# A change to a kernel

A Trainium2 kernel in raw Bass. Each change is traced through the code before it is run; then its result is given, and at the end why.

## The inputs

From the reference program:

~~~python
D_MODEL = 1024
BATCH = 1
SEQ = 512
DEPTH = 2
N_A = max(1, DEPTH // 2)
N_B = DEPTH - N_A
HGRN_HEADS = 8
HGRN_DK = D_MODEL // HGRN_HEADS
HGRN_DV = D_MODEL // HGRN_HEADS
HGRN_FDIM = HGRN_HEADS * HGRN_DK
HGRN_CHUNK = 16
SB_HEADS = 8
SB_HEAD_DIM = 128
SB_DIM = SB_HEADS * SB_HEAD_DIM
SB_QBLOCK = 128
PEER_HEADS = 4
PEER_NKEYS = 128
PEER_N = PEER_NKEYS * PEER_NKEYS
PEER_DK = 256
PEER_TOPK = 16
PEER_TOKEN_BLOCK = 128
NORM_EPS = 1e-6
DEPTH_2 = 1
H_A = 4
DK_A = 128
DV_A = 128
W_A = H_A * DV_A
CONV_W = 4
CHUNK = 64
H_B = 4
R_KV = 128
DV_B = 128
W_B = H_B * DV_B
H_IDX = 8
D_IDX = 64
TOPK_MAX = 256
Q_BLOCK = 128
N_BUCKETS = 32
MAX_EXACT = 16
MAX_DIST = 128
EPS = 1e-6
SPLITS = (3 * W_A, W_A, H_A, H_A, H_B * R_KV, R_KV, W_B, H_IDX * D_IDX, D_IDX, H_IDX)
SPLIT_OFFSETS = (3072 // 2, 2048, 2052, 2056, 2568, 2696, 3208, 3720, 3784)
D_IN = 3792
_drawn_inputs = setup_inputs
def setup_inputs(seed=0):
    out = dict(first_inputs(seed))
    for name, value in second_inputs(seed + 1).items():
        if name != "x":
            out[name + "_2"] = value
    return out
def setup_inputs(seed=0):
    import zlib
    import numpy as np
    out = dict(_drawn_inputs(seed))
    spreads = {}
    factors = {'norm_mix_g': 5.547,
     'norm_ffn_g': 11.333,
     'hgrn_lb_logits': 3.596,
     'hgrn_onorm_g': 7.281,
     'kv_ada_b': 5.399,
     'kv_norm_g': 7.911,
     'final_norm_g': 2.695,
     'b_ada_2': 4.402,
     'g_gdn_2': 27.914,
     'g_kv_2': 8.0,
     'rel_bias_2': 2.828,
     'g_post_2': 10.834}
    for name, (base, spread) in spreads.items():
        noise = np.random.default_rng([zlib.crc32(name.encode()), seed]).standard_normal(out[name].shape)
        drawn = base * np.exp(spread * noise) if base else spread * noise
        out[name] = __import__('jax').numpy.asarray(drawn.astype(out[name].dtype))
    for name, factor in factors.items():
        out[name] = (out[name] * factor).astype(out[name].dtype)
    return out
~~~

## The kernel

This version passes the check below. Parts that the changes do not touch are left out, as marked.

~~~python
import math
from contextlib import ExitStack
import numpy as np
import concourse.bass as bass
from concourse import mybir
P = 128
D = 1024
S = 512
NB = S // P
KT = D // P
NK = 128
NSLOT = 64
# ... lines 13 to 28 left out
ADD, SUB, MUL, MAX = ALU.add, ALU.subtract, ALU.mult, ALU.max
SH1, SC1, G1, SH2, SC2, G2 = range(6)
LAYER1, MKV, MA2, NVEC = 6, 12, 14, 17
# ... lines 32 to 34 left out
    blocks = {}
    def add(name, a):
        blocks[name] = np.ascontiguousarray(np.broadcast_to(a, (P, a.shape[1])), dtype=np.float32)
# ... lines 38 to 74 left out
    return np.concatenate(list(blocks.values()), axis=1), at
# ... lines 76 to 91 left out
class Engine:
    def __init__(self):
        self.queue, self.work = [], 0
    def wait(self, sem, n=None):
        n = sem.n if n is None else n
        assert n <= sem.n, "a wait for what is not queued yet"
        if n > 0:
            self.queue.append(lambda e: e.wait_ge(sem.handle, n))
    def do(self, fn, inc=None, by=1):
# ... lines 101 to 118 left out
class Vector(Engine):
# ... lines 120 to 122 left out
    def tt(self, out, a, b, op, inc=None):
        return self.op(lambda e: e.tensor_tensor(out, a, b, op), columns(out), inc)
    def ts(self, out, a, s, op, inc=None):
        return self.op(lambda e: e.tensor_scalar(out, a, s, None, op), columns(out) // 2, inc)
    def ts2(self, out, a, s1, op0, s2, op1, inc=None):
        return self.op(lambda e: e.tensor_scalar(out, a, s1, s2, op0, op1), columns(out) // 2, inc)
    def stt(self, out, a, s, b, op0, op1, inc=None):
        return self.op(lambda e: e.scalar_tensor_tensor(out, a, s, b, op0, op1), columns(out), inc)
    def dot(self, out, a, b, acc, inc=None):
        return self.op(lambda e: e.tensor_tensor_reduce(
            out=out, in0=a, in1=b, scale=1.0, scalar=0.0, op0=MUL, op1=ADD, accum_out=acc), columns(a), inc)
    def copy(self, out, a, inc=None):
        return self.op(lambda e: e.tensor_copy(out, a), columns(out) // 2, inc)
    def reduce(self, out, a, op, inc=None):
        return self.op(lambda e: e.tensor_reduce(out, a, AX_X, op), columns(a), inc)
    def recip(self, out, a, inc=None):
        return self.op(lambda e: e.reciprocal(out, a), columns(a), inc)
    def zero(self, out, inc=None):
        return self.op(lambda e: e.memset(out, 0.0), columns(out) // 2, inc)
    def pick(self, out, mask, a, inc=None):
        return self.op(lambda e: e.copy_predicated(out, mask, a), columns(out), inc)
    def max8(self, out, a, inc=None):
        return self.op(lambda e: e.max(out, a), columns(a), inc)
    def index8(self, out, m, a, inc=None):
        return self.op(lambda e: e.max_index(out, m, a), columns(a), inc)
    def strike(self, out, m, a, v, inc=None):
        return self.op(lambda e: e.match_replace(out, m, a, v), columns(a), inc)
class Scalar(Engine):
# ... lines 151 to 153 left out
    def act(self, out, a, func, scale=1.0, bias=0.0, accum=None, inc=None):
        if func in (ACT.Exp, ACT.Ln) and self.table != "exp and ln":
            nc = self.nc
            self.table = "exp and ln"
            self.do(lambda e: e.add_instruction(mybir.InstLoadActFuncSet(
                name=nc.get_next_instruction_name(), act_func_set_id=6, ins=[], outs=[])))
        elif func in (ACT.Gelu, ACT.Silu, ACT.Sigmoid):
            self.table = func
        if accum is None:
            return self.do(lambda e: e.activation(out, a, func, scale=scale, bias=bias), inc)
        return self.do(lambda e: e.activation(out, a, func, scale=scale, bias=bias, accum_out=accum), inc)
    def copy(self, out, a, scale=1.0, inc=None):
        return self.act(out, a, ACT.Copy, scale=scale, inc=inc)
class Tensor(Engine):
    def mm(self, out, lhsT, rhs, start, stop, inc=None):
        self.work += max(64, columns(out))
        return self.do(lambda e: e.matmul(out, lhsT, rhs, start=start, stop=stop, skip_group_check=True), inc)
    def turn(self, out, a, ident, inc=None):
# ... lines 172 to 175 left out
        self.mem, self.off, self.n = mem, off, n
# ... lines 177 to 179 left out
    def c(self, o, n):
        assert o + n <= self.n
        return self.mem[:, self.off + o:self.off + o + n]
# ... lines 183 to 186 left out
    def part(self, o, n):
        assert o + n <= self.n
        return Tile(self.mem, self.off + o, n)
class Lane:
    def __init__(self, banks, full):
        self.banks, self.full, self.end = banks, full, []
class Kernel:
    def __init__(self, nc, ctx, io):
# ... lines 195 to 197 left out
        self.V, self.A, self.T = Vector(), Scalar(nc), Tensor()
        self.G, self.L = Loader(), Loader()
        self.bank = [ctx.enter_context(nc.psum_tensor(f"ps{k}", [P, 512], F32)) for k in range(8)]
        self.M = Lane([4, 5, 6, 7], sem("mix_full"))
        self.K = Lane([2, 3], sem("key_full"))
# ... lines 203 to 210 left out
        self.s_wdone = sem("wdone")
# ... lines 212 to 214 left out
        self.s_proj, self.s_gate = sem("proj"), sem("fgate")
        self.s_cols1, self.s_row = sem("cols1"), sem("row")
        self.s_k1, self.s_lf, self.s_ex, self.s_kd, self.s_qd, self.s_kt, self.s_lev, self.s_sc, self.s_state, \
            self.s_og = (sem(n) for n in ("k1", "lf", "ex", "kd", "qd", "kt", "lev", "sc", "state", "og"))
        self.s_res, self.s_hmix, self.s_hend, self.s_fin = (sem(n) for n in ("res", "hmix", "hend", "fin"))
        self.s_rsM, self.s_rsK = sem("rsM"), sem("rsK")
        self.s_hn2, self.s_hT, self.s_qr, self.s_score, self.s_tk, self.s_gexp, self.s_gates, self.s_expert = (
            sem(n) for n in ("hn2", "hT", "qr", "score", "tk", "gexp", "gates", "expert"))
        self.s_dot, self.s_gelu, self.s_wt, self.s_diag, self.s_acc, self.s_vadd, self.s_tail = (
            sem(n) for n in ("dot", "gelu", "wt", "diag", "acc", "vadd", "tail"))
        self.s_dg, self.s_nTa, self.s_nTv, self.s_am, self.s_head, self.s_sp, self.s_spv, self.s_a, self.s_run, \
            self.s_ot = (sem(n) for n in ("dg", "nTa", "nTv", "am", "head", "sp", "spv", "a", "run", "ot"))
        self.s_conv, self.s_y, self.s_sq, self.s_qk, self.s_z = (
            sem(n) for n in ("conv", "y", "sq", "qk", "z"))
        self.s_ga, self.s_gv, self.s_inv, self.s_invT, self.s_xs, self.s_kv, self.s_s2, self.s_oa = (
            sem(n) for n in ("ga", "gv", "inv", "invT", "xs", "kvg", "s2", "oa"))
        self.s_ck, self.s_ckT, self.s_rl, self.s_idx, self.s_lg, self.s_p, self.s_pT, self.s_ob = (
            sem(n) for n in ("ck", "ckT", "rl", "idx", "lg", "pr", "pT", "ob"))
# ... lines 233 to 235 left out
    def place(self, ctx, nc):
        mem = ctx.enter_context(nc.sbuf_tensor("mem", [P, 53208], F32))
# ... lines 238 to 256 left out
        self.hid2, self.wgt2 = [tile(64) for _ in range(2)], [tile(64) for _ in range(2)]
# ... lines 258 to 260 left out
        self.c_era, self.scr = self.sM.part(0, 608), self.sM.part(608, 6080)
# ... lines 262 to 264 left out
        self.wuv, self.carry = tile(512), tile(36)
        self.utiles = [tile(D) for _ in range(4)]
# ... lines 267 to 276 left out
        self.xa, self.xb = big.part(12 * D, 2 * D), big.part(14 * D, 2 * D)
# ... lines 278 to 292 left out
    def small(self, n):
        o = self.nsmall
        self.nsmall += n
        return self.smalls.c(o, n)
# ... lines 297 to 303 left out
        self.L.dma(tile.c(0, o), self.io["consts"][:, lo:lo + o], self.s_consts)
    def col(self, name, k=0, n=None):
        o, w = COLS[name]
# ... lines 307 to 314 stand in the diff
        lane.end = [(sem, sem.n) for sem in sems]
    def weight(self, src, width=P):
        i = self.nw
# ... lines 318 to 323 left out
    def start(self):
        io, A, V, T, L = self.io, self.A, self.V, self.T, self.L
# ... lines 326 to 329 left out
        self.load_consts(self.scr.part(1536, 384), FOR_BIAS)
# ... lines 331 to 334 left out
        A.act(self.cact.ap, self.col("c", 0, 16), ACT.Silu, inc=self.s_cact)
        V.wait(self.s_cact)
        T.wait(self.s_cact)
    def bias_rows(self):
        A, T, L = self.A, self.T, self.L
        rb, onehot = self.col("rel_bias")[0:32], self.const["bucket"][0:32]
        rows = self.scr.part(1920, 4 * 384)
# ... lines 342 to 344 left out
        for h in range(4):
            A.wait(self.K.full, h + 1)
            A.copy(rows.c(h * 384, 384), self.bank[2 + h][:, 0:384], inc=self.s_bias)
# ... lines 348 to 371 left out
        V = self.V
# ... lines 373 to 385 left out
        T = self.T
# ... lines 387 to 392 left out
        V = self.V
# ... lines 394 to 419 left out
        T, A = self.T, self.A
# ... lines 421 to 428 left out
    def rstd(self, src, junk, r, sem, scale=1.0 / D):
        A = self.A
        A.act(junk, src, ACT.Square, accum=r, inc=sem)
        A.wait(sem)
        A.act(r, r, ACT.Ln, scale=scale, bias=self.const["eps"], inc=sem)
        A.wait(sem)
        A.act(r, r, ACT.Exp, scale=-0.5, inc=sem)
    def lower_bounds(self):
        V, A, T = self.V, self.A, self.T
# ... lines 438 to 444 left out
        A.act(e, e, ACT.Exp, inc=self.s_row)
        V.wait(self.s_row)
        V.tt(m, e[:, 0:8], e[:, 8:16], ADD, inc=s)
        V.wait(s)
        V.recip(m, m, inc=s)
# ... lines 450 to 452 left out
        V.ts2(om, lb, -1.0, MUL, 1.0, ADD, inc=s)
        T.wait(s)
        self.lb, self.om = lb, om
    def of_blocks(self, tiles, blocks, o):
        o += tiles[0].off - self.big.off
        return self.big.r(NB, 4 * D)[:, blocks[0]:blocks[0] + len(blocks), o:o + P]
    def hgrn_gain(self):
        V = self.V
        self.a1 = self.small(8)
        V.wait(self.s_mod, SC1 + 1)
        V.stt(self.a1, self.m(SC1), 1.0, self.col("mix_g", 0, 8), ADD, MUL, inc=self.s_am)
        V.wait(self.s_am)
        self.A.wait(self.s_am)
    def hgrn_rows(self, c0, blocks, x, banks, dst, func):
        T, A = self.T, self.A
        n = len(blocks) * P
        xv = x.r(KT, n)
        for c in range(KT):
# ... lines 471 to 480 left out
            A.act(self.of_blocks(dst, blocks, c * P), bank[:, 0:n].rearrange("p (a b) -> p a b", b=P), func,
                  inc=self.s_proj)
    def hgrn_heads(self, c0, blocks, x, banks, dst, gain):
        T, A, V = self.T, self.A, self.V
        n = len(blocks) * P
        xv = x.r(KT, n)
        for c in range(KT):
# ... lines 488 to 492 left out
                     inc=self.s_wdone if kt == KT - 1 else None)
            done = self.s_wdone.n
            yield
# ... lines 496 to 504 stand in the diff
        V.wait(self.s_row)
        for b in blocks:
            V.tt(self.F[b].ap, self.F[b].ap, om.ap, MUL, inc=self.s_gate)
        n = self.s_gate.n - len(blocks)
        for i, b in enumerate(blocks):
            V.wait(self.s_gate, n + i + 1)
            V.tt(self.F[b].ap, self.F[b].ap, lb.ap, ADD, inc=self.s_gate)
    def hgrn_project(self, blocks):
        V, A, T, M = self.V, self.A, self.T, self.M
        self.begin(M)
        X = self.scr
# ... lines 516 to 518 left out
        yield from self.normed_T(blocks, X.part(4 * D, 2 * P), X.part(4 * D + 2 * P, D), [(self.a1, self.m(SH1), x)])
# ... lines 520 to 522 left out
        T.wait(self.s_row)
        A.wait(self.s_gacc, 2 * EARLY)
        yield from self.hgrn_rows(KT, blocks, x, [4, 5], self.F, ACT.Sigmoid)
        self.hgrn_gates(blocks, lb, om)
        yield from self.hgrn_heads(0, blocks, x, [6, 7], self.Q, None)
        self.n_q = self.s_proj.n
        A.wait(self.s_mod, NVEC)
        yield from self.hgrn_rows(2 * KT, blocks, x, [4, 5], self.Vt, ACT.Copy)
        self.n_v = self.s_proj.n
        yield from self.hgrn_heads(3 * KT, blocks, x, [6, 7], self.Gt, self.col("onorm"))
        self.end(M, self.s_proj, self.s_gate)
    def hgrn(self, b):
        V, A, T, M = self.V, self.A, self.T, self.M
        self.begin(M)
        X = self.scr
        k1, ec, en, kl, kt_ = (X.part(k * D, D) for k in range(5))
# ... lines 539 to 541 left out
        bank, full = self.bank, M.full
# ... lines 543 to 549 left out
        V.wait(self.s_gate)
        V.ts2(k1.ap, f.ap, -1.0, MUL, 1.0, ADD, inc=self.s_k1)
        A.wait(self.s_k1)
        A.act(f.ap, f.ap, ACT.Ln, inc=self.s_lf)
# ... lines 554 to 588 left out
        V.tt(q.ap, q.ap, ec.ap, MUL, inc=self.s_qd)
# ... lines 590 to 598 left out
        V.zero(sc.ap, inc=self.s_sc)
# ... lines 600 to 675 left out
        if not last:
            for i in range(2):
                V.wait(full, n_s[i])
                if b == 0:
                    V.copy(self.S0.c(i * 512, 512), bank[4 + i][:, :], inc=self.s_state)
                    continue
                for j in range(4):
                    hd = 4 * i + j
                    s = self.S0.c(hd * P, P)
                    V.stt(s, s, muv[:, hd, 24:25], bank[4 + i][:, j * P:(j + 1) * P], MUL, ADD,
# ... lines 686 to 695 left out
        A.act(sq.ap, sq.ap, ACT.Exp, scale=-0.5, inc=self.s_ex)
        yield
        V.wait(self.s_ex)
        V.wait(self.s_gate)
        V.tt(g.ap, g.ap, sq.ap, MUL, inc=self.s_og)
        V.wait(self.s_og)
        for i in range(2):
            V.tt(g.c(i * 512, 512), bank[6 + i][:, :], g.c(i * 512, 512), MUL, inc=self.s_og)
        self.end(M, self.s_og)
# ... lines 705 to 717 stand in the diff
            bank = self.bank[4 + c % 4]
            T.wait(self.s_res, res0 + c - 3)
            for i, b in enumerate(blocks):
                for kt in range(KT):
                    T.mm(bank[:, i * P:(i + 1) * P], lhs(b, kt), w[:, kt, :], kt == 0 and i == 0, kt == KT - 1,
# ... lines 723 to 728 stand in the diff
            V.tt(tmp, bank[:, 0:n].rearrange("p (a b) -> p a b", a=nb), g1, MUL, inc=self.s_res)
            V.wait(self.s_res)
            V.tt(h[:, :, c * P:(c + 1) * P], h[:, :, c * P:(c + 1) * P], tmp, ADD, inc=self.s_hmix)
        self.end(M, self.s_hmix)
        yield
    def peer_rows(self, layer, lane, banks):
        V, A, T, L = self.V, self.A, self.T, self.L
        o = LAYER1 * layer
        for sem, n in self.K.end:
            L.wait(sem, n)
        L.dma(self.subk.ap, self.io["subk"][layer, :, :], self.s_subk)
        self.begin(lane)
        a2 = self.small(8)
        V.wait(self.s_mod, o + SC2 + 1)
        V.stt(a2, self.m(o + SC2), 1.0, self.col("ffn_g", 8 * layer, 8), ADD, MUL, inc=self.s_cols1)
        T.wait(self.s_cols1)
        A.wait(self.s_hn2)
        self.spread(self.A2, a2, banks, lane.full)
        yield
        T.wait(self.s_row)
        self.spread(self.B2, self.m(o + SH2), banks, lane.full)
        self.end(lane, self.s_row)
        yield
    def peer_gain(self, layer):
        A, T, K = self.A, self.T, self.K
        self.begin(K)
        T.wait(self.s_mod, LAYER1 * layer + G2 + 1)
        A.wait(self.s_hend)
        self.spread(self.G2, self.m(LAYER1 * layer + G2), K.banks, K.full)
        self.end(K, self.s_row)
# ... lines 759 to 769 stand in the diff
            r = self.small(1)
            if 0 < g < 3:
                A.wait(self.s_mod, NVEC)
# ... lines 773 to 778 stand in the diff
            V.tt(x.ap, x.ap, self.B2.ap, ADD, inc=self.s_hn2)
            T.wait(self.s_hn2)
            full = []
# ... lines 782 to 788 left out
            for half in range(2):
                A.wait(K.full, full[half])
                A.copy(hv[:, 4 * half:4 * half + 4, i * P:(i + 1) * P],
# ... lines 792 to 794 left out
        for c in range(KT):
# ... lines 796 to 802 left out
            yield
            A.wait(self.s_wdone, done)
            A.copy(qv[:, c, :], bank[:, 0:n], inc=self.s_qr)
# ... lines 806 to 812 stand in the diff
        qv = qr.r(KT, len(blocks) * P)
        sc, cand = X.part(0, D), X.part(D, D)
        vals, idx, idf = (X.part(2 * D + k * P, P) for k in range(3))
# ... lines 816 to 827 left out
        yield
        for half in range(2):
            A.wait(K.full, n - 1 + half)
# ... lines 831 to 836 stand in the diff
        for hp in range(8):
            V.wait(tk, n[hp])
            n[hp] = V.index8(i16[:, hp, 0:8], v16[:, hp, 0:8], s[:, hp, :], inc=tk)
# ... lines 840 to 853 left out
        n_cand = V.tt(c4, v4[:, :, 0, :].unsqueeze(3).broadcast_to([P, 4, 16, 16]),
                      v4[:, :, 1, :].unsqueeze(2).broadcast_to([P, 4, 16, 16]), ADD, inc=tk)
        V.wait(tk, n_cand - 1)
        n_idf = V.copy(idf.ap, idx.u32, inc=tk)
# ... lines 858 to 878 left out
        V.wait(self.s_hend, g - 2)
        n = V.tt(gv, b4, b4[:, :, 0:1].broadcast_to([P, 4, 16]), SUB, inc=tk)
        A.wait(tk, n)
        A.act(gate.ap, gate.ap, ACT.Exp, inc=self.s_gexp)
        yield
        V.wait(tk, n_flat)
        V.ts(au.u32[:, 0:64], flat.u32, 4, ALU.logical_shift_right, inc=tk)
# ... lines 886 to 902 left out
        V.tt(gv, gv, rs.unsqueeze(2).broadcast_to([P, 4, 16]), MUL, inc=self.s_gates)
# ... lines 904 to 914 left out
        V.stt(e.c(0, 64), e.c(0, 64), float(NK), e.c(64, 64), MUL, ADD, inc=tk)
# ... lines 916 to 924 left out
        V, G = self.V, self.G
# ... lines 926 to 936 left out
    def stream_gelu(self, ev):
        A = self.A
        g, j = divmod(ev, NSLOT)
        if j == 0:
            A.wait(self.s_hend, g - 1)
# ... lines 942 to 944 left out
        V = self.V
# ... lines 946 to 952 left out
        A = self.A
# ... lines 954 to 964 left out
    def stream_add(self, ev):
        V, G, T = self.V, self.G, self.T
# ... lines 967 to 976 left out
        if engine == "T":
            T.wait(self.s_diag, n + 1)
            T.wait(self.s_v[s], 16 * (ev // 4 + 1))
            if j == 0:
                T.wait(self.s_hend, g)
# ... lines 982 to 984 left out
        else:
# ... lines 986 to 988 left out
            if j == 1:
                V.wait(self.s_hend, g)
# ... lines 991 to 994 left out
    def stream_end(self, g):
        V = self.V
# ... lines 997 to 999 left out
        V.wait(self.s_row)
# ... lines 1001 to 1003 left out
        V.tt(acc.ap, acc.ap, self.G2.ap, MUL, inc=self.s_tail)
        V.wait(self.s_tail)
        V.tt(h, h, acc.ap, ADD, inc=self.s_hend)
    def turned(self, blocks, dg, junk):
        V, A, T, M = self.V, self.A, self.T, self.M
        n = len(blocks) * P
        r = self.small(len(blocks))
        for i, b in enumerate(blocks):
            self.rstd(self.h[b].ap, junk.ap, r[:, i:i + 1], self.s_rsM)
            if i < len(blocks) - 1:
                A.wait(self.s_rsM)
        yield
        V.wait(self.s_rsM)
        for i, b in enumerate(blocks):
            V.ts(dg.c(i * P, P), self.const["ident"], r[:, i:i + 1], MUL, inc=self.s_dg)
        T.wait(self.s_dg)
        per = 512 // n
        full = []
        for u in range(KT // per):
            for q in range(per):
                j = u * per + q
                for i, b in enumerate(blocks):
                    last = q == per - 1 and i == len(blocks) - 1
                    f = T.mm(self.bank[4 + u][:, q * n + i * P:q * n + (i + 1) * P], self.h[b].c(j * P, P),
                             dg.c(i * P, P), q == 0 and i == 0, True, inc=M.full if last else None)
            full.append(f)
            if u % 2:
                yield
        return full
    def affine(self, blocks, full, affines):
        V, A, T, M = self.V, self.A, self.T, self.M
        n = len(blocks) * P
        per = 512 // n
        for u, f in enumerate(full):
            (V, A)[u % 2].wait(M.full, f)
            for q in range(per):
                j = u * per + q
                for scale, shift, tile in affines:
                    src, dst = self.bank[4 + u][:, q * n:(q + 1) * n], tile.r(KT, n)[:, j, :]
                    if u % 2 == 0:
                        V.ts2(dst, src, scale[:, j:j + 1], MUL, shift[:, j:j + 1], ADD, inc=self.s_nTv)
                    else:
                        A.act(dst, src, ACT.Identity, scale=scale[:, j:j + 1], bias=shift[:, j:j + 1], inc=self.s_nTa)
            if u % 2:
                yield
        T.wait(self.s_nTv)
        T.wait(self.s_nTa)
    def normed_T(self, blocks, dg, junk, affines):
        full = yield from self.turned(blocks, dg, junk)
        yield from self.affine(blocks, full, affines)
    def proj_heads(self, x, n, weight, chunks, put):
        T = self.T
        xv = x.r(KT, n)
        for c in chunks:
            w = self.weight(self.io[weight][c, :, :])
            bank = self.bank[4 + self.fills % 4]
            T.wait(self.s_head, self.s_head.n - 3)
# ... lines 1061 to 1068 left out
    def mix_gain(self, layer):
        A, T, M = self.A, self.T, self.M
        self.begin(M)
        T.wait(self.s_mod, LAYER1 * layer + G1 + 1)
        A.wait(self.s_hmix)
        self.spread(self.G1, self.m(LAYER1 * layer + G1), [4, 5], M.full)
        self.end(M, self.s_row)
        yield
    def sb_consts(self):
# ... lines 1078 to 1103 stand in the diff
            A.copy(kc[:, blocks[0]:blocks[0] + nb, c, :], bank[:, 0:n].rearrange("p (a b) -> p a b", b=P),
                   inc=self.s_head)
        yield from self.proj_heads(self.xa, n, "kv_w", range(KT), put_k)
        vc, xv = self.VC.r(NB, D), self.xa.r(KT, n)
        for c in range(KT):
            w = self.weight(self.io["kv_w"][KT + c, :, :])
            bank = self.bank[4 + self.fills % 4]
            T.wait(self.s_head, self.s_head.n - 3)
# ... lines 1112 to 1119 left out
            A.copy(vc[:, blocks[0]:blocks[0] + nb, c * P:(c + 1) * P],
                   bank[:, 0:n].rearrange("p (a b) -> p a b", b=P), inc=self.s_head)
        qv = self.pair.r4(nb, KT, P)
        def put_q(c, bank):
            A.act(qv[:, :, c, :], bank[:, 0:n].rearrange("p (a b) -> p a b", b=P), ACT.Copy,
                  scale=1.0 / math.sqrt(HD), inc=self.s_head)
        yield from self.proj_heads(self.xb, n, "sb_w_q", range(KT), put_q)
# ... lines 1127 to 1133 stand in the diff
        ot = self.xa.r4(len(blocks), KT, P)[:, i]
        X = self.scr
        sp = [[X.part(512 * (2 * k + half), 512) for half in range(2)] for k in range(2)]
        a = [[X.part(2048 + 512 * (2 * k + half), 512) for half in range(2)] for k in range(2)]
# ... lines 1138 to 1140 left out
        full = [None, None]
        for n in keys:
            own, k = n == b, n % 2
            for half in range(2):
                if not own:
# ... lines 1146 to 1157 left out
                A.wait(self.s_sp, self.s_sp.n - 1)
                A.act(sp[k][half].ap, sp[k][half].ap, ACT.Exp, scale=-1.0, inc=self.s_sp)
            for half in range(2):
# ... lines 1161 to 1166 stand in the diff
            if own:
                for half in range(2):
                    V.wait(self.s_spv, self.s_spv.n - 1)
# ... lines 1170 to 1173 left out
            for half in range(2):
                T.wait(self.s_spv, spv - 1 + half)
                T.mm(z[half][:, :], self.const["ntri"], sp[k][half].ap, False, False)
                if own:
# ... lines 1178 to 1188 left out
            if 0 < n < b:
                later = sp[1 - k] if n == b - 1 else run
                for half in range(2):
# ... lines 1192 to 1194 left out
                    V.tt(run[half].ap, later[half].ap, sp[k][half].ap, ADD, inc=self.s_run)
            yield
            for half in range(2):
                T.wait(self.s_a, self.s_a.n - 1 + half)
                for j in range(4):
                    hd = 4 * half + j
                    n_o = T.mm(o[half][:, j * P:(j + 1) * P], vc[:, n, hd * P:(hd + 1) * P], a[k][half].c(j * P, P),
                               own and j == 0, n == 0, inc=M.full if j == 3 else None)
        yield
        for half in range(2):
            A.wait(M.full, n_o - 1 + half)
            A.copy(ot[:, 4 * half:4 * half + 4, :], o[half][:, :].rearrange("p (a b) -> p a b", a=4), inc=self.s_ot)
        self.end(M, self.s_ot)
        yield
    def second_rows(self):
        A, M = self.A, self.M
        self.begin(M)
        A.wait(self.s_hmix)
        self.spread(self.FG, self.col("final_g"), [4, 5], M.full)
        self.end(M, self.s_row)
        yield
    def second_setup(self):
        V, A, T, L, K = self.V, self.A, self.T, self.L, self.K
        self.begin(K)
        for sem, n in K.end:
# ... lines 1220 to 1234 left out
        V.wait(self.s_row)
        self.end(K, self.s_row)
        yield
    def second_project(self, b):
        V, A, T, M = self.V, self.A, self.T, self.M
        self.begin(M)
        X = self.sM
        junk = X.part(0, D)
        r = self.small(1)
        A.wait(self.s_hend, NB + b + 1)
        self.rstd(self.h[b].ap, junk.ap, r, self.s_rsM)
        V.wait(self.s_rsM)
        V.wait(self.s_row)
        V.stt(self.h[b].ap, self.h[b].ap, r, self.FG.ap, MUL, MUL, inc=self.s_fin)
        if b == 0:
            self.a2 = self.small(8)
            V.stt(self.a2, self.m(MA2 + 1), 1.0, self.col("g_pre"), ADD, MUL, inc=self.s_am)
            V.zero(self.carry.ap, inc=self.s_conv)
# ... lines 1253 to 1256 left out
        for e in (V, A, T):
            e.wait(self.s_fin)
            e.wait(self.s_am)
        yield
        yield from self.normed_T([b], X.part(D, P), junk, [(self.a2, self.m(MA2), self.x2T)])
# ... lines 1262 to 1264 left out
        def put_t(c, bank):
            A.copy(self.tm.c(P * c, (P, 16)[c]), bank[:, 0:(P, 16)[c]], inc=self.s_head)
# ... lines 1267 to 1277 left out
        yield from self.proj_heads(x, P, "w_in_2", list(range(4)) + [28], self.put_second(b))
        self.n_in = self.s_head.n
        self.end(M, self.s_head)
    def put_second(self, b):
        A, xc = self.A, self.XC.r(12, P + 3)
        def put(c, bank):
            src = bank[:, 0:P]
            if c < 4:
                A.copy(self.IQ.r(4, P)[:, c, :], src, inc=self.s_head)
            elif c < 8:
                A.copy(self.QB.r(4, P)[:, c - 4, :], src, scale=P ** -0.5, inc=self.s_head)
            elif c < 20:
                A.copy(xc[:, c - 8, 3:3 + P], src, inc=self.s_head)
            else:
                A.copy(self.IK.c(b * P, P), src, inc=self.s_head)
# ... lines 1293 to 1315 stand in the diff
                for tile in tiles:
                    wt = cw[:, 12 * tap + tile:12 * tap + tile + 1]
                    if tap == 0:
                        V.ts(ys[:, tile, :], xc[:, tile, 0:P], wt, MUL, inc=self.s_y)
                    else:
                        V.wait(self.s_y, self.s_y.n - 3)
                        V.stt(ys[:, tile, :], xc[:, tile, tap:tap + P], wt, ys[:, tile, :], MUL, ADD, inc=self.s_y)
            A.wait(self.s_conv)
            A.wait(self.s_y)
            A.act(xc[:, 4 * g:4 * g + 4, 3:3 + P], ys[:, 4 * g:4 * g + 4, :], ACT.Silu, inc=self.s_sq)
            if g < 2:
                A.wait(self.s_sq)
                A.act(sq[g].r(4, P), xc[:, 4 * g:4 * g + 4, 3:3 + P], ACT.Square, inc=self.s_sq)
                squares = self.s_sq.n
        for _ in chunks:
            yield
        self.n_qb[b] = self.s_head.n
        T.wait(self.s_sq, squares)
        T.wait(self.s_head)
# ... lines 1335 to 1344 left out
        for g in range(2):
            V.wait(self.s_sq, self.s_sq.n - 1 + g)
            sl = xc[:, 4 * g:4 * g + 4, 3:3 + P]
            V.tt(sl, sl, sq[g].r(4, P), MUL, inc=self.s_qk)
        self.end(M, self.s_sq, self.s_qk)
    def second_gates(self, b):
        T, A = self.T, self.A
        xv = self.x2T.r(KT, P)
        z0 = self.s_z.n
        T.wait(self.s_rl)
# ... lines 1355 to 1368 left out
    def gdn_block(self, b):
        V, A, T, M = self.V, self.A, self.T, self.M
        self.begin(M)
        bank, full = self.bank, M.full
        ga, gv = self.s_ga, self.s_gv
        xc = self.XC.r(12, P + 3)
# ... lines 1375 to 1377 left out
        X = self.sM
# ... lines 1379 to 1390 left out
        A.act(beta, tm.c(128, 4), ACT.Exp, scale=-1.0, inc=ga)
# ... lines 1392 to 1394 left out
        V.ts(beta, beta, 1.0, ADD, inc=gv)
        V.wait(gv)
        V.recip(beta, beta, inc=gv)
        A.wait(gv, gv.n - 2)
        A.act(e, x, ACT.Abs, inc=ga)
        A.wait(ga)
        A.act(e, e, ACT.Exp, scale=-1.0, inc=ga)
        A.wait(ga)
        A.act(e, e, ACT.Ln, bias=self.const["one"], inc=ga)
        yield
        V.wait(ga)
        V.stt(g, x, 0.0, e, MAX, ADD, inc=gv)
# ... lines 1407 to 1515 left out
        for c in range(2):
# ... lines 1517 to 1540 left out
            if first:
                V.copy(new.ap, bank[4 + c][:, :], inc=self.s_s2)
            else:
                V.wait(self.s_s2)
                for h in range(4):
                    gl = egb.r(4, P)[:, h, 64 * c + 63:64 * c + 64]
                    V.stt(new.c(h * P, P), old.c(h * P, P), gl, bank[4 + c][:, h * P:(h + 1) * P], MUL, ADD,
# ... lines 1548 to 1558 left out
        A.act(sq.ap, sq.ap, ACT.Exp, scale=-0.5, inc=ga)
# ... lines 1560 to 1564 left out
        V.stt(sq.r(4, P), sq.r(4, P), self.col("g_gdn"), self.ZA.r(4, P), MUL, MUL, inc=gv)
# ... lines 1566 to 1569 left out
        self.end(M, self.s_oa)
        yield
    def dsa_block(self, b):
        V, A, T, K = self.V, self.A, self.T, self.K
        self.begin(K)
        full, bank = K.full, self.bank
        kl = (b + 1) * P
# ... lines 1577 to 1583 stand in the diff
        for e in (A, V, T):
            e.wait(self.s_head, self.n_in)
        self.rstd(tm.c(0, P), lg.c(0, P), r1, self.s_rsK, scale=1.0 / P)
        yield
        V.wait(self.s_rsK)
        V.stt(ck, tm.c(0, P), r1, self.col("g_kv"), MUL, MUL, inc=self.s_ck)
# ... lines 1590 to 1593 left out
        A.copy(self.CKT.c(b * P, P), bank[2][:, 0:P], inc=self.s_ckT)
        T.wait(self.s_ckT)
        gates = self.second_gates(b)
        if b > 0:
# ... lines 1598 to 1622 stand in the diff
            sel = score.c(0, kl)
            for _ in range(16):
                V.wait(self.s_idx)
                V.max8(m8, sel, inc=self.s_idx)
                V.wait(self.s_idx)
                V.strike(sel, m8, sel, -3e38, inc=self.s_idx)
                step(gates)
                yield
            V.wait(self.s_idx)
            V.ts2(sel, sel, -2e38, ALU.is_gt, -BIG, MUL, inc=self.s_idx)
            V.wait(self.s_idx)
        else:
            sel = self.const["negc"]
        for _ in gates:
            yield
        qb = self.QB.r(4, P)
        old = max(0, kl - 2 * P)
# ... lines 1640 to 1642 left out
        T.wait(self.s_head, self.n_qb[b])
        T.wait(self.s_rl)
        for h in range(5):
            if h < 4:
                k = bank[2 + h % 2]
                T.wait(self.s_lg, lg0 + h - 1)
                T.mm(k[:, 0:kl], qb[:, h, :], self.CKT.c(0, kl), True, False)
                if b > 0:
                    T.mm(k[:, kl - 2 * P:kl - P], ident, self.toep.c(512 + h * P, P), False, False)
                n = T.mm(k[:, kl - P:kl], ident, self.toep.c(h * P, P), False, True, inc=full)
                yield
                x = lg.c(h * kl, kl)
                V.wait(full, n)
                if old:
                    V.stt(x[:, 0:old], k[:, 0:old], self.col("rel31")[:, h:h + 1], sel[:, 0:old], ADD, ADD)
                V.tt(x[:, old:kl], k[:, old:kl], sel[:, old:kl], ADD, inc=self.s_lg)
        lv = lg.r(4, kl)
        V.wait(self.s_lg)
        V.reduce(mx, lv, MAX, inc=self.s_p)
        V.wait(self.s_p)
        V.ts(mx, mx, -1.0, MUL, inc=self.s_p)
# ... lines 1664 to 1669 left out
        V.recip(rs, rs, inc=self.s_p)
# ... lines 1671 to 1707 left out
        T = self.T
# ... lines 1709 to 1715 left out
        V, A, T, L, K = self.V, self.A, self.T, self.L, self.K
# ... lines 1717 to 1737 left out
        V.tt(y.ap, y.ap, self.h[b].ap, ADD, inc=self.s_y2)
# ... lines 1739 to 1742 left out
    def prologue(self):
        M, x, blocks = self.M, self.hnT, [0, 1]
# ... lines 1745 to 1749 left out
        self.T.wait(self.s_row)
# ... lines 1751 to 1754 left out
        full = run(self.turned(blocks, self.scr.part(0, 2 * P), self.scr.part(512, D)))
# ... lines 1756 to 1758 left out
        self.T.wait(self.s_row)
# ... lines 1760 to 1762 left out
        for _ in self.hgrn_rows(KT, blocks, x, [2, 3], self.F, ACT.Sigmoid):
            step(side)
        self.hgrn_gates(blocks, lb, om)
        for _ in self.hgrn_heads(0, blocks, x, [2, 3], self.Q, None):
# ... lines 1767 to 1771 left out
        for _ in self.hgrn_rows(2 * KT, blocks, x, [2, 3], self.Vt, ACT.Copy):
# ... lines 1773 to 1775 left out
        for _ in self.hgrn_heads(3 * KT, blocks, x, [2, 3], self.Gt, self.col("onorm")):
# ... lines 1777 to 1791 left out
        M = [("out 0", [], 0, self.hgrn_out([0])),
             ("hgrn 1", [], 0, self.hgrn(1)),
             ("out 1", [], 0, self.hgrn_out([1])),
             ("project 23", [], 0, self.hgrn_project([2, 3])),
             ("hgrn 2", [], 0, self.hgrn(2)),
             ("hgrn 3", [], 0, self.hgrn(3)),
# ... lines 1798 to 1800 left out
        K = [("query 0", ["out 0"], 0, self.peer_query([0], 0, self.F[0], self.Q[0])),
             ("topk 0", [], 0, self.peer_topk([0], 0, 0, self.Q[0])),
             ("gain2 0", [], 0, self.peer_gain(0)),
             ("query 1", ["out 1", "mods"], 0, self.peer_query([1], 0, a1, a2)),
             ("topk 1", [], 0, self.peer_topk([1], 0, 0, a2)),
             ("query 23", ["out 23"], e, self.peer_query([2, 3], 0, b1, b2)),
# ... lines 1807 to 1832 left out
    def advance(self, ev, k, rate=None):
        lane = self.lanes[k]
# ... lines 1835 to 1857 left out
        T, V = self.T, self.V
# ... lines 1859 to 1891 left out
        for sem in self.s_out:
            self.L.wait(sem)
def step(job, n=1):
    for _ in range(n):
        try:
            next(job)
        except StopIteration:
            return False
    return True
# ... lines 1901 to 1906 left out
def build(nc, io):
    with ExitStack() as ctx:
# ... lines 1909 to 1912 left out
        def _(e):
            k.L.run(e)
        @block.gpsimd
        def _(e):
            k.G.run(e)
        @block.vector
        def _(e):
            k.V.run(e)
        @block.scalar
        def _(e):
            k.A.run(e)
        @block.tensor
        def _(e):
            k.T.run(e)
def lay_out(a):
    def chunks(w, width=P):
# ... lines 1929 to 1956 left out
    qkv, za, ba, aa, qb, ck, zb, iq, ik, iw = np.split(w, [1536, 2048, 2052, 2056, 2568, 2696, 3208, 3720, 3784], axis=1)
# ... lines 1958 to 1974 left out
~~~

## The check

Each version is built for the chip and then run in the instruction-level simulator with its race detector on. The run must end, and the outputs must be finite and agree with the reference within bounds. A version can fail by a data race, a semaphore race, a deadlock, NaN or inf, wrong values, a read of memory that it has not written, or a refusal by the build. The simulator fills memory that was never written with NaN and refuses most reads of bytes that still belong to an earlier tile.

## Change 1, to the kernel above

~~~diff
--- before.py
+++ after.py
@@ -307,8 +307,8 @@
         return self.colv.c(o + k, w if n is None else n)
     def m(self, vec):
         return self.colv.c(8 * vec, 8)
-    def begin(self, lane):
-        for e in (self.V, self.A, self.T):
+    def begin(self, lane, *engines):
+        for e in engines or (self.V, self.A, self.T):
             for sem, n in lane.end:
                 e.wait(sem, n)
     def end(self, lane, *sems):
@@ -496,9 +496,12 @@
             out = self.of_blocks(dst, blocks, c * P)
             A.wait(self.s_wdone, done)
             A.act(out, bank[:, 0:n].rearrange("p (a b) -> p a b", b=P), ACT.Silu, inc=self.s_proj)
-            if gain is not None:
+            if gain is not None and c % 2:
+                yield
                 V.wait(self.s_proj)
-                V.ts(out, out, gain[:, c:c + 1], MUL, inc=self.s_gate)
+                for k in (c - 1, c):
+                    out = self.of_blocks(dst, blocks, k * P)
+                    V.ts(out, out, gain[:, k:k + 1], MUL, inc=self.s_gate)
     def hgrn_gates(self, blocks, lb, om):
         V = self.V
         V.wait(self.s_proj)
@@ -705,13 +708,11 @@
         yield
     def out_proj(self, blocks, weight, lhs, ready):
         V, T, M = self.V, self.T, self.M
-        self.begin(M)
+        self.begin(M, T)
         nb = len(blocks)
         n = nb * P
         h = self.h4.r(NB, D)[:, blocks[0]:blocks[0] + nb]
         T.wait(ready)
-        V.wait(self.s_row)
-        V.wait(self.s_hend)
         res0 = self.s_res.n
         for c in range(KT):
             w = self.weight(self.io[weight][c, :, :])
@@ -723,6 +724,10 @@
                          inc=self.s_wdone if kt == KT - 1 and i == nb - 1 else None)
             done = self.s_wdone.n
             yield
+            if c == 0:
+                self.begin(M, V)
+                V.wait(self.s_row)
+                V.wait(self.s_hend)
             tmp = self.scr.part((c % 2) * 256, n).r(nb, P)
             g1 = self.G1.c(c * P, P).unsqueeze(1).broadcast_to([P, nb, P])
             V.wait(self.s_wdone, done)
@@ -759,11 +764,10 @@
         yield
     def peer_query(self, blocks, layer, hT, qr):
         V, A, T, K = self.V, self.A, self.T, self.K
-        self.begin(K)
+        self.begin(K, A, T)
         n = len(blocks) * P
         hv, qv = hT.r(KT, n), qr.r(KT, n)
         A.wait(self.s_hmix)
-        V.wait(self.s_row)
         for i, b in enumerate(blocks):
             g = NB * layer + b
             x = self.hn3[g % 3]
@@ -773,6 +777,9 @@
             A.wait(self.s_dot, NSLOT * (g - 2))
             self.rstd(self.h[b].ap, x.ap, r, self.s_rsK)
             yield
+            if i == 0:
+                self.begin(K, V)
+                V.wait(self.s_row)
             V.wait(self.s_rsK)
             V.stt(x.ap, self.h[b].ap, r, self.A2.ap, MUL, MUL, inc=self.s_hn2)
             V.wait(self.s_hn2)
@@ -806,7 +813,7 @@
         self.end(K, self.s_qr)
     def peer_topk(self, blocks, i, layer, qr):
         V, A, T, K, tk = self.V, self.A, self.T, self.K, self.s_tk
-        self.begin(K)
+        self.begin(K, A, T)
         X = self.sK
         b = blocks[i]
         g = NB * layer + b
@@ -831,6 +838,7 @@
             A.copy(sc.c(half * 512, 512), self.bank[2 + half][:, :], inc=self.s_score)
         yield
         v16, i16 = vals.r(KT, 16), idx.u32.rearrange("p (a b) -> p a b", a=KT)
+        self.begin(K, V)
         V.wait(self.s_score)
         n = [V.max8(v16[:, hp, 0:8], s[:, hp, :], inc=tk) for hp in range(8)]
         yield
@@ -1078,26 +1086,27 @@
         for sem, n in self.M.end:
             self.L.wait(sem, n)
         self.load_consts(self.c_era, FOR_SB)
-        for e in (self.V, self.T):
+        yield
+        V = self.V
+        for e in (V, self.T):
             e.wait(self.s_consts)
-        yield
+        self.akv, self.aq = self.small(8), self.small(8)
+        V.stt(self.akv, self.m(MKV + 1), 1.0, self.col("kv_g"), ADD, MUL, inc=self.s_am)
+        V.stt(self.aq, self.m(LAYER1 + SC1), 1.0, self.col("mix_g", 8, 8), ADD, MUL, inc=self.s_am)
+        for e in (V, self.A):
+            e.wait(self.s_am)
     def sb_project(self, blocks):
         V, A, T, M = self.V, self.A, self.T, self.M
-        self.begin(M)
-        for sem, n in self.K.end:
-            A.wait(sem, n)
-            V.wait(sem, n)
+        self.begin(M, A, T)
         nb = len(blocks)
         n = nb * P
-        akv, am = self.small(8), self.small(8)
-        V.stt(akv, self.m(MKV + 1), 1.0, self.col("kv_g"), ADD, MUL, inc=self.s_am)
-        V.stt(am, self.m(LAYER1 + SC1), 1.0, self.col("mix_g", 8, 8), ADD, MUL, inc=self.s_am)
-        V.wait(self.s_am)
-        A.wait(self.s_am)
         for e in (A, T):
             e.wait(self.s_hend, blocks[-1] + 1)
-        yield from self.normed_T(blocks, self.scr.part(0, n), self.scr.part(512, D),
-                                 [(akv, self.m(MKV), self.xa), (am, self.m(LAYER1 + SH1), self.xb)])
+        full = yield from self.turned(blocks, self.scr.part(0, n), self.scr.part(512, D))
+        for e in (A, V):
+            self.begin(self.K, e)
+            self.begin(M, e)
+        yield from self.affine(blocks, full, [(self.akv, self.m(MKV), self.xa), (self.aq, self.m(LAYER1 + SH1), self.xb)])
         self.fills = 0
         kc = self.KC.r4(NB, KT, P)
         def put_k(c, bank):
@@ -1127,7 +1136,7 @@
         self.end(M, self.s_head)
     def sb_attend(self, blocks, i):
         V, A, T, M = self.V, self.A, self.T, self.M
-        self.begin(M)
+        self.begin(M, A, T)
         b = blocks[i]
         q = self.pair.r4(len(blocks), KT, P)[:, i]
         kc, vc = self.KC.r4(NB, KT, P), self.VC.r(NB, D)
@@ -1161,6 +1170,8 @@
                 A.wait(self.s_sp, self.s_sp.n - 1)
                 A.act(sp[k][half].ap, sp[k][half].ap, ACT.Ln, bias=self.const["one"], inc=self.s_sp)
             yield
+            if own:
+                self.begin(M, V)
             for half in range(2):
                 V.wait(self.s_sp, self.s_sp.n - 1 + half)
                 V.stt(sp[k][half].ap, z[half][:, :], 0.0, sp[k][half].ap, MAX, ADD, inc=self.s_spv)
@@ -1293,23 +1304,26 @@
         return put
     def second_rest(self, b):
         V, A, T, M = self.V, self.A, self.T, self.M
-        self.begin(M)
+        self.begin(M, A, T)
         X, x, put = self.sM, self.x2T, self.put_second(b)
         xc = self.XC.r(12, P + 3)
         carry = self.carry.c(0, 36).rearrange("p (a b) -> p a b", a=12)
         ys, cw = X.part(2048, 12 * P).r(12, P), self.col("conv")
         sq = [X.part(512 * g, 512) for g in range(2)]
-        V.wait(self.s_conv)
-        V.copy(xc[:, :, 0:3], carry, inc=self.s_conv)
         chunks = self.proj_heads(x, P, "w_in_2", list(range(8, 20)) + list(range(4, 8)), put)
-        step(chunks)
-        yield
+        for _ in range(2):
+            step(chunks)
+            yield
         for g in range(3):
             tiles = range(4 * g, 4 * g + 4)
             for _ in tiles:
                 step(chunks)
                 yield
-            V.wait(self.s_head)
+            if g == 0:
+                self.begin(M, V)
+                V.wait(self.s_conv)
+                V.copy(xc[:, :, 0:3], carry, inc=self.s_conv)
+            V.wait(self.s_head, self.s_head.n - 1)
             V.wait(self.s_conv)
             V.copy(carry[:, 4 * g:4 * g + 4], xc[:, 4 * g:4 * g + 4, P:P + 3], inc=self.s_conv)
             for tap in range(4):
@@ -1577,7 +1591,7 @@
         ident, tm = self.const["ident"], self.tm
         X = self.sD
         score, lg, pt, sm = X.part(0, 512), X.part(512, 2048), X.part(2560, 2048), X.c(4608, 32)
-        rl = [pt.part(512 * k, 512) for k in range(3)]
+        rl = [pt.part(512 * k, 512) for k in range(4)]
         dg, o = score, lg.part(0, 512)
         iw, m8, mx, rs, r1 = sm[:, 0:8], sm[:, 8:16], sm[:, 16:20], sm[:, 20:24], sm[:, 24:25]
         ck = self.CKN.c(b * P, P)
@@ -1598,25 +1612,26 @@
             iq = self.IQ.r(4, P)
             V.ts(iw, tm.c(136, 8), 8 ** -0.5 * 64 ** -0.5, MUL, inc=self.s_idx)
             idx0, rl0 = self.s_idx.n, self.s_rl.n
-            for hh in range(9):
+            for hh in range(10):
                 if hh < 8:
                     rows = slice(64 * (hh % 2), 64 * (hh % 2) + 64)
                     T.wait(self.s_rl, rl0 + hh - 1)
                     n = T.mm(bank[3 - hh % 2][:, 0:kl], iq[rows, hh // 2, :], self.IK.c(0, kl)[rows], True, True,
                              inc=full)
-                if hh > 0:
-                    x = rl[(hh - 1) % 3].c(0, kl)
-                    V.wait(self.s_rl, rl0 + hh)
-                    V.wait(self.s_idx, idx0 + hh - 1)
-                    if hh == 1:
+                if hh > 1:
+                    k = hh - 2
+                    x = rl[k % 4].c(0, kl)
+                    V.wait(self.s_rl, rl0 + k + 1)
+                    V.wait(self.s_idx, idx0 + k)
+                    if k == 0:
                         V.ts(score.c(0, kl), x, iw[:, 0:1], MUL, inc=self.s_idx)
                     else:
-                        V.stt(score.c(0, kl), x, iw[:, hh - 1:hh], score.c(0, kl), MUL, ADD, inc=self.s_idx)
+                        V.stt(score.c(0, kl), x, iw[:, k:k + 1], score.c(0, kl), MUL, ADD, inc=self.s_idx)
                 if hh < 8:
                     yield
                     A.wait(full, n)
-                    A.wait(self.s_idx, idx0 + hh - 2)
-                    A.act(rl[hh % 3].c(0, kl), bank[3 - hh % 2][:, 0:kl], ACT.Relu, inc=self.s_rl)
+                    A.wait(self.s_idx, idx0 + hh - 3)
+                    A.act(rl[hh % 4].c(0, kl), bank[3 - hh % 2][:, 0:kl], ACT.Relu, inc=self.s_rl)
             d = score.c(b * P, P)
             V.wait(self.s_idx)
             V.tt(d, d, self.const["negc"], ADD, inc=self.s_idx)
~~~

### Trace

1. The hunks in order.
 - `begin` takes optional engines.
 - `hgrn_heads` applies the gain in pairs after an extra yield (Gt, `s_proj`, `s_gate`).
 - `out_proj` starts with T only, and V's waits move behind the first yield (scr, banks 4-7, `s_res`).
 - `peer_query` and `peer_topk` delay V's begin (hn3, sK, `K.end`).
 - `sb_consts` yields earlier and computes `akv` and `aq`. `sb_project` splits `normed_T` and delays the K waits (xa, xb, scr).
 - `sb_attend` delays V's begin (sp).
 - `second_rest` runs one chunk further ahead and delays the carry copy (xc, carry, `s_head`, `s_conv`).
 - `dsa_block` has four `rl` buffers and a loop of ten trips (banks 2-3, `s_rl`, `s_idx`).

2. `begin`. `engines or (V, A, T)` keeps the old behaviour for a bare call. A late call reads `lane.end` at that later moment. Only `end` replaces it, and the visible jobs call it as their last act on the lane, so a late begin on a job's own lane sees the same list. Could a late wait deadlock? `assert n <= sem.n` means every such wait names increments already queued, so the order of emission is itself a feasible execution. No cycle can form.

3. `hgrn_heads`. For c = 0 the activation is queued and no V work follows. For c = 1 there is a yield, `V.wait(self.s_proj)` on the full count, then `V.ts` for k = 0 and 1. The last pair is c = 7, giving k = 6, 7, so all eight are scaled once. `out` is rebound after the activation of the same trip has been queued, with a captured `out`; is the closure a problem? `V.ts` and `A.act` take it as a parameter, so each lambda holds its own value. `self.end(M, self.s_proj, self.s_gate)` follows the generator's end, and `hgrn` does `V.wait(self.s_gate)` before `V.tt(g.ap, g.ap, sq.ap...)`. Closed.

4. `out_proj`. T waits for `M.end` before writing bank 4. V's first access is `tmp` at c = 0, behind `begin(M, V)`, `s_row` and `s_hend`. T's bank reuse at c = 4 waits `res0 + 1`, which is V's first product; at c = 7, `res0 + 4`, the product of c = 3 in the same bank 7. A no longer waits here. Does the next job lose an order on A? It waits for `s_hmix`, which V raises only after waiting for the older `M.end`, so the order carries over.

5. `peer_query`. A writes `hn3` through `rstd` after its own `begin(K, A, T)`. V's first use of `x`, `A2` and `r` is after `begin(K, V)`, `s_row` and `s_rsK`. For i = 1 the waits have already passed on V. The job ends on `s_qr`, raised by A behind T's products, which follow `T.wait(self.s_hn2)`.

6. `peer_topk`. A fills `sc` after waiting for `K.end`. V's first visible write is `max8` into `vals`, behind `begin(K, V)` and `V.wait(self.s_score)`. Lines 816 to 827 are left out; no printed line puts V work there. Closed on what is printed.

7. `sb_consts`. The two `V.stt` need vectors 13 and 7 of `m`. Is their writing ordered before V? `A.wait(self.s_mod, NVEC)` in `hgrn_project` precedes the Vt activations and the later Gt ones; V waits `s_proj` for the Gt gains. V is therefore past the 17th vector by then. The results go to fresh `small` columns, `s_am` is waited by V and A, and both are the engines that use them in `affine`. The position of `sb_consts` in the M list is left out, but the SB constants it loads are meant for these jobs.

8. `sb_project`, first half. In `turned` A writes `junk` in scr after `begin(M, A, T)`. V writes `dg` in scr without its own begin. Is that an unordered overwrite? V first does `V.wait(self.s_rsM)` for the full count, and those increments come from A after A has waited `M.end`. Ordered. T writes banks 4-7 after its own M wait, and reads h after `s_hend`.

9. `sb_project`, second half. The K waits protect xb, which lies in `big` and which K jobs use too. The first write to xa or xb is in `affine`, after `begin(self.K, e)` for both writers. If `K.end` has moved to a later job meanwhile, does that still imply the earlier job ended? The later job's A and T (and V, later) waited for the earlier list before raising their own end semaphores. It does. KC, VC and `pair` are written by A after those waits too.

10. `sb_attend`. `sp` is written by A after its begin. V joins in the own-key trip, just ahead of `V.wait(self.s_sp, ...)` and the first printed `V.stt`. The start flag `own and j == 0` puts the own key first. Lines 1146 to 1157 are left out; the printed lines show no earlier V access.

11. `second_rest`. Chunks are 8 to 19, then 4 to 7, sixteen in all. Before, 5 steps preceded g = 0 and V waited for every queued `s_head`. Now 6 steps precede it, one more put is queued, and V waits for n - 1, the same put as before. With the put after the yield that is put 3 of tiles 0-3. For g = 1, 10 steps queue puts 0-8 and the wait reaches 7; for g = 2, 14 steps queue 0-12 and the wait reaches 11. `s_head` is raised by A alone in the printed puts, and the Trainium skill's PSUM page says that ScalarE's queue is strict FIFO.

12. The carry copy in `second_rest`. It writes xc columns 0-2 after `begin(M, V)` and `V.wait(self.s_conv)`; A's early puts write columns 3 onward, so they are disjoint. The `V.wait(self.s_conv)` that follows orders this copy before `carry` is overwritten and before tap 0 reads columns 0:P. `ys` is also first written after the begin.

13. `dsa_block`. `pt` has 2048 columns, so four parts of 512 fit exactly. At hh = 0 and 1 no V work runs. At hh = 2, k = 0 waits `rl0 + 1` and `idx0`. At hh = 5, V consumes k = 3 from `rl[3]`, while A writes `rl[1]`, last read by k = 1, whose increment is `idx0 + 2`; A waits `idx0 + 5 - 3`. At hh = 7 A writes `rl[3]` and waits `idx0 + 4`, the read of k = 3. hh = 8 and 9 consume k = 6 and 7, so all eight heads are added.

14. Banks in that loop. At hh, T waits `rl0 + hh - 1`, which is the activation of hh - 2 from the same bank. `V.wait(self.s_idx, idx0 + k)` orders the in-place sum, which the Trainium skill's Vector page requires, since it says the DRAIN does not make a same-engine read-after-write safe. The fourth `rl` part is old `pt` space; `begin(K)` here still waits on all three engines, so the previous block's readers are done.

15. Weighing. Every moved wait still precedes the first visible access of its engine or is carried by another semaphore, and the counts agree. The riskiest new access is V's `dg` write in `sb_project` with no begin, closed by `V.wait(self.s_rsM)`. The residue is in the left-out lines and in how the extra yields shift the interleaving of lanes. The forecast is a pass.

Verdict before the run: it passes the check (chance of passing: 88 in 100).

### Result

The version passed the check.

## Why change 1 passed

A near version failed with a data race:

~~~text
RaceCondition: Single-core race (core 0)
READ(mem) without proper synchronization with prior op WRITE(mem) which is Activation instruction #647, but this READ is only synchronized with Activation instructions through #645.
Prior Instruction I-12105 : ACT Activation wait:S[wdone]>=203 out=[dt.float32@mem_set+43592:[[53208, 128], [1, 128]]] in=[dt.float32@ps6_set:[[512, 128], [1, 128]], 0, 1, 0] func=ActivationFunctionType.Copy  update:S[head]++1
Current Instruction I-8701 : DVE TensorCopy wait:S[conv]>=2 out=[dt.float32@mem_set+31896:[[53208, 128], [1, 12]]] in=[dt.float32@mem_set+43324:[[53208, 128], [131, 4], [1, 3]]]  update:S[conv]++1
~~~

From that version to this one:

~~~diff
--- before.py
+++ after.py
@@ -1312,6 +1312,7 @@
         sq = [X.part(512 * g, 512) for g in range(2)]
         chunks = self.proj_heads(x, P, "w_in_2", list(range(8, 20)) + list(range(4, 8)), put)
-        step(chunks)
-        yield
+        for _ in range(2):
+            step(chunks)
+            yield
         for g in range(3):
             tiles = range(4 * g, 4 * g + 4)
~~~

The tightest place is `second_rest`. V no longer waits for every queued projection copy but for `V.wait(self.s_head, self.s_head.n - 1)`, then reads the last three columns of four tiles of `xc` into `carry`. That count is right only if one more put than needed is already queued. `for _ in range(2):` around `step(chunks)` supplies it: six steps precede g = 0, puts 0 to 4 are queued, and n - 1 names put 3, the last tile read.

The near version made one step there, so five steps queued puts 0 to 3 and n - 1 named put 2. Its message fits to the element. The TensorCopy reads from 43324 with step 131, so `xc` starts at 43324 - 128 = 43196. The Activation writes from 43592 = 43196 + 3·131 + 3, which is tile 3, columns 3 to 130. The copy reads 43717 to 43719 there, the last three elements of that write, with V ordered only through Activation #645 and not #647.

The rule comes from the code and the message: a counted wait must reach the increment of the last write that is read. A runs its queue in order by the PSUM page, so reaching put 3 covers the earlier puts too.

On a chip. No chip run of this version is shown, and a pass in the simulator leaves that open.

The trace in hindsight. The forecast was right. Step 11 decided it: its counts of 6, 10 and 14 steps, and of waits reaching puts 3, 7 and 11, recount correctly. It assumed that each put follows the yield, in the left-out lines of `proj_heads`; the near version's race at tile 3 confirms that. Step 15 ranked the `dg` write as riskiest, while the near run shows the narrowest margin in step 11. Steps 6 and 10 rested on left-out lines for earlier V work, step 7 on the unseen place of `sb_consts`; the simulator's race detector raised nothing on them.

To carry over. When a wait for all queued increments becomes a wait for all but the newest, count the producer's steps before the first trip and check that the named increment is still the last write the consumer reads.
